# A change to a kernel

A Trainium2 kernel in raw Bass. Each change is traced through the code before it is run; then its result is given, and at the end why.

## The inputs

From the reference program:

~~~python
D_MODEL = 2048
BATCH = 1
SEQ = 256
DEPTH = 1
NSA_HEADS = 16
NSA_GROUPS = 4
NSA_HEADS_PER_GROUP = NSA_HEADS // NSA_GROUPS
NSA_HEAD_DIM = 64
NSA_ROPE_DIM = NSA_HEAD_DIM // 4
CMP_BLOCK = 32
CMP_STRIDE = 16
CMP_HIDDEN = 256
SEL_BLOCK = 64
SEL_TOPK = 16
WINDOW = 512
N_NSA_BRANCHES = 3
MLA_HEADS = 16
MLA_Q_RANK = 512
MLA_KV_RANK = 256
MLA_NOPE_DIM = 64
MLA_ROPE_DIM = 32
MLA_V_DIM = 64
PEER_HEADS = 8
PEER_N_KEYS = 128
PEER_N_EXPERTS = PEER_N_KEYS * PEER_N_KEYS
PEER_QUERY_DIM = 256
PEER_TOPK = 16
PEER_TOKEN_BLOCK = 128
N_BRANCHES = 2
ROPE_THETA = 500000.0
NORM_EPS = 1e-6
Q_BLOCK = 128
SEL_Q_BLOCK = 32
NEG_INF = -1e30
FORCE_BONUS = 1e4
IN_SIZES = (NSA_HEADS * NSA_HEAD_DIM,
            N_NSA_BRANCHES * 2 * NSA_GROUPS * NSA_HEAD_DIM,
            N_NSA_BRANCHES * NSA_HEADS,
            MLA_Q_RANK,
            MLA_KV_RANK,
            MLA_ROPE_DIM,
            N_BRANCHES * D_MODEL)
IN_COLS = sum(IN_SIZES)
~~~

The reference program's inputs, by name, type and shape:

~~~text
x: float32 [1, 256, 2048]
c: float32 [1, 2048]
positions: int32 [1, 256]
ada_w: float32 [1, 2048, 12288]
ada_b: float32 [1, 12288]
attn_pre_g: float32 [1, 2048]
attn_post_g: float32 [1, 2048]
w_in: float32 [1, 2048, 7504]
cmp_pe: float32 [1, 2, 32, 64]
cmp_w1: float32 [1, 2, 2048, 256]
cmp_b1: float32 [1, 2, 256]
cmp_w2: float32 [1, 2, 256, 64]
mla_q_norm_g: float32 [1, 512]
mla_w_q_up: float32 [1, 512, 1536]
mla_kv_norm_g: float32 [1, 256]
mla_w_kv_up: float32 [1, 256, 2048]
w_branch_nsa: float32 [1, 1024, 2048]
w_branch_mla: float32 [1, 1024, 2048]
w_out: float32 [1, 2048, 2048]
ffn_pre_g: float32 [1, 2048]
ffn_post_g: float32 [1, 2048]
peer_w_q: float32 [1, 2048, 2048]
peer_sub_keys: float32 [1, 8, 2, 128, 128]
peer_u: float32 [1, 16384, 2048]
peer_v: float32 [1, 16384, 2048]
~~~

## The kernel

This version passes the check below. Parts that the changes do not touch are left out, as marked.

~~~python
from contextlib import ExitStack
import numpy as np
import concourse.bass as bass
from concourse import mybir
ALU = mybir.AluOpType
ACT = mybir.ActivationFunctionType
AX_X = mybir.AxisListType.X
F32 = mybir.dt.float32
F32R = mybir.dt.float32r
I32 = mybir.dt.int32
U32 = mybir.dt.uint32
P = 128
D = 2048
SEQ = 256
NT = SEQ // P
KD = D // P
NC = 512
HEADS, GROUPS, HD = 16, 4, 64
# ... lines 19 to 22 left out
NCMP = (SEQ - CB) // CS + 1
# ... lines 24 to 34 left out
NSA_SCALE = HD ** -0.5
MLA_SCALE = MD ** -0.5
PH, NK, TOPK = 8, 128, 16
RING = 8
RING0 = 5
BATCH = 4
# ... lines 41 to 48 left out
class Chain:
    def __init__(self, eng, sem):
        self.eng, self.sem, self.n, self.i, self.step = eng, sem, 0, None, 0
    def did(self, ins):
        ins.then_inc(self.sem, 1)
        self.n += 1
        return ins
    def wait(self):
        self.eng.wait_ge(self.sem, self.n if self.i is None else self.i * self.step + self.n)
    def link(self, ins):
        self.did(ins)
        self.wait()
# ... lines 61 to 65 left out
def build(nc, x, c, positions, ada_w, ada_b, attn_pre_g, attn_post_g, w_in, cmp_pe, cmp_w1, cmp_b1, cmp_w2,
          mla_q_norm_g, mla_w_q_up, mla_kv_norm_g, mla_w_kv_up, w_branch_nsa, w_branch_mla, w_out,
          ffn_pre_g, ffn_post_g, peer_w_q, peer_sub_keys, peer_u, peer_v, out):
    mod_dram = nc.dram_tensor("mod_rows", [4, D], F32).ap()
# ... lines 70 to 79 left out
    with ExitStack() as ctx:
# ... lines 81 to 110 left out
        gates = at(o_g, NT, 2, D)
        x_tok = at(o_g, NT, D)
        X0 = at(o_g + 16 * KW, NT, D)
        ada_ring = at(o_e, ADA_SLOTS, D)
        mod_const = at(o_f, 3, KD)
        mod_cols = at(o_f + KW, 2, KD)
        acc = at(o_c, D)
# ... lines 118 to 155 left out
        merged = [at(o_a, D), at(o_e + 24 * KW, D)]
        mergedT = [at(o_a + 8 * KW, KD, P), at(o_f + 16 * KW, KD, P)]
        y, h2T = merged, mergedT
        X = [at(o_g, D), at(o_g + 16 * KW, D)]
        h2 = [at(o_g + 8 * KW, D), at(o_g + 24 * KW, D)]
        gate_a_row = [at(o_c, D), at(o_f + 24 * KW, D)]
        scale_f_row, shift_f_row = at(o_e, D), at(o_e + 8 * KW, D)
        ys = at(o_f + 8 * KW, D)
# ... lines 164 to 168 left out
        sk_raw = at(o_i, 2 * PH, P)
        skT = at(o_p + 19 * KW, 2 * PH, NK)
        ada_late = at(o_p + 19 * KW, D)
        scores = [at(o_i, PH, 2 * NK), at(o_e + 24 * KW, PH, 2 * NK)]
        gate_f_row = at(o_f + 8 * KW, D)
# ... lines 174 to 178 left out
        sq_junk = at(o_s, NC)
        early_u = [o_f, o_c, o_e, o_e + 8 * KW, o_a]
        early_v = [o_w + 8 * KW, o_w + 16 * KW, o_w + 24 * KW, o_w, o_a + 8 * KW]
        Urow0 = [at(o, D) for o in early_u]
        Vrow0 = [at(o, D) for o in early_v]
        first_free = (PH * TOPK) % RING0
        slots_u = [o_p, o_p + 8 * KW, o_p + 16 * KW] + early_u[first_free:] + early_u[:first_free]
        slots_v = [o_f + 16 * KW, o_f + 24 * KW, o_i] + early_v[first_free:] + early_v[:first_free]
        Urow = [at(o, D) for o in slots_u]
        slot_sem = [5, 6, 7] + [(first_free + i) % RING0 for i in range(RING0)]
        sem_base = [16 * len(range(i, PH * TOPK, RING0)) if i < RING0 else 0 for i in slot_sem]
        Vrow = [at(o, D) for o in slots_v]
# ... lines 191 to 216 left out
        ysq = sb("ysq", [P, NT, D // NC])
# ... lines 218 to 237 left out
        coef = sb("coef", [P, TOPK])
        PS = ctx.enter_context(nc.psum_tensor("PS", [P, 8, 512], F32))
        dve_done, pool_done = sem("dve_done"), sem("pool_done")
# ... lines 241 to 256 left out
        rope_ready, q_roped, kdup_ready, y_sum = sem("rope_ready"), sem("q_roped"), sem("kdup_ready"), sem("y_sum")
# ... lines 258 to 287 left out
        u_in = [sem(f"u_in{i}") for i in range(RING)]
        v_in = [sem(f"v_in{i}") for i in range(RING)]
        u0_free, v0_free = sem("u0_free"), sem("v0_free")
        u_free, v_free = sem("u_free"), sem("v_free")
        gelu_ready, coef_ready, diag_ready, y_ready = sem("gelu_ready"), sem("coef_ready"), sem("diag_ready"), sem("y_ready")
        y_scaled, sq_done = sem("y_scaled"), sem("sq_done")
        out_ready, out_stored = sem("out_ready"), sem("out_stored")
        MAIN = (2, 3, 4, 0, 1, 5)
        QTRS = D // NC
        STEPS = tuple((k, 2) for k in range(0, KD, 2))
# ... lines 298 to 301 left out
        for q, (k0, s) in enumerate(STEPS):
            early = s if q == len(STEPS) - 1 else s // 2
            FIRST += [(q, WIDE45, k0 + k) for k in range(s)] + [(q, WIDE23, k0 + k) for k in range(early)]
            FIRST += [(q, TAILS, k0 + k) for k in range(0, s, 2)] + [(q, WIDE23, k0 + k) for k in range(early, s)]
        FIRST_TILES = len(FIRST)
        def first_done(q, kind):
            return max(m + 1 for m, f in enumerate(FIRST) if f[0] == q and f[1] == kind)
        CH_QUP, CH_KVUP, CH_GATE = HEADS * MD // NC, HEADS * 2 * MN // NC, 8
        TAIL0 = len(MAIN) * NC
        TAIL = GM0 - TAIL0
        W_C3, W_C4, W_CMP, W_G0 = 40, 48, 56, 64
        W_QUP = W_G0 + 6 * 8
        W_KVUP = W_QUP + CH_QUP * 2
        W_G5 = W_KVUP + CH_KVUP
        W_BR = W_G5 + 2 * 8
        GATES = (0, 6, 1, 2, 3, 4, 5, 7)
        MIX = 3 * 4 * 8
        def w2_landed(i):
            return 16 * (len(range(i % W2SLOTS, W_BR + MIX, WSLOTS)) + i // W2SLOTS + 1)
        def gate_tile(c_):
            return W_G0 + 8 * c_ if c_ < 6 else W_G5 + 8 * (c_ - 6)
        TB_H = 8
        TURN_AT = (20, 22, 36, 38)
        Q_AT = ((73, 82, MIX, MIX + 2), (82, 88, MIX, MIX + 2))
        SC_AT = ((74, 85, MIX + 1, MIX + 3), (85, 91, MIX + 1, MIX + 3))
# ... lines 327 to 334 stand in the diff
        LAG = 4
        SLOTS = PH * TOPK + LAG
        FIRST1 = 5
        MIX1 = FIRST1 + 2 * UNITS + 8
        def unit_slot(n):
            return FIRST1 + (2 * n if n <= NSA_UNITS else 2 * n + 4)
        def head_slot(p, hh):
            return unit_slot(NSA_UNITS + p) - 2 + hh if p else FIRST1 + hh
        NORM = MIX1 + 63 // 2
        H2_SLOT = NORM + 7
        def mix_slot(i):
            if i < 64:
                return MIX1 + i // 2
            return H2_SLOT + 1 + (i - 64) // 2 if i < MIX else H2_SLOT + 17 + i - MIX
        TOPK_AT, GEXP_AT = (1, 4, 7, 10), 8
        V_BEFORE = {10: 0, 11: 0, 12: 0, 13: 1, 14: 2, 15: 2, 16: 2}
        DOTS_AT = {6: (6, 7, 8, 9), 7: (), 8: (10,), 9: (11,), 10: (12,), 11: (), 12: (13,), 13: ()}
        EARLY_V = (MIX, MIX + 1, MIX + 2)
        ROW0 = 2 * KD
        RMS_X, RMS_LAT, RMS_Y, RMS_X1, RMS_F = 0, 2, 6, 8, 10
        def first_acc(q):
            c0, n = q % 2 * 2 * NC, STEPS[q][1] * P
            return acc[:, c0:c0 + 2 * n]
        ADA_FIRST = [(q, j, 4 * 2 // s) for q, (k0, s) in enumerate(STEPS) for j in range(0, KD, 4 * 2 // s)]
# ... lines 359 to 370 left out
        def _(sp):
            for t in range(NT):
                sp.dma_start(X0[:, t, :], x_v[:, t, :]).then_inc(x_in, 16)
            def load(m, src, cols=NC):
                if m >= WSLOTS:
                    sp.wait_ge(w_used, m - WSLOTS + 1)
                sp.dma_start(wring[:, m % WSLOTS, :, 0:cols], src).then_inc(w_landed[m % WSLOTS], 16)
# ... lines 378 to 380 left out
            for m, (q, kind, k) in enumerate(FIRST):
                sp.wait_ge(ada_used, 1 + m * 4 // 5)
                if kind == TAILS:
                    load(m, win_v[:, k:k + 2, TAIL0:GM0], TAIL)
                else:
                    if m >= WSLOTS:
                        sp.wait_ge(w_used, m - WSLOTS + 1)
                    c0 = (MAIN[0] if kind == WIDE23 else MAIN[2]) * NC
                    sp.dma_start(wide[:, m % WSLOTS, :], win_v[:, k, c0:c0 + 2 * NC]).then_inc(w_landed[m % WSLOTS], 16)
            load_chunk(W_C3, MAIN[3] * NC)
            load_chunk(W_C4, MAIN[4] * NC)
            for k in range(8):
                m = W_CMP + k
                sp.wait_ge(w_used, m - WSLOTS + 1)
                sp.dma_start(w1ring[:, m % WSLOTS, :, :],
# ... lines 396 to 405 left out
            def mix_src(i):
                stage, half, k = i // 32, i // 16 % 2, i % 16
                cols = slice(half * 2 * NC, (half + 1) * 2 * NC)
# ... lines 409 to 411 left out
            def mod_row(dst, k, landed):
                sp.dma_start(dst, mod_dram[k, :].partition_broadcast(P)).then_inc(landed, 16)
            for i in range(MIX):
                m = W_BR + i
                sp.wait_ge(w_used, m - WSLOTS + 1)
                if QUERIES <= i < QUERIES + NARROW:
                    n, k = (i - QUERIES) // 8, 2 * ((i - QUERIES) % 8)
                    sp.dma_start(wring[:, m % WSLOTS, :, :], wpq_v[:, k:k + 2, n * NC:(n + 1) * NC]).then_inc(
                        w_landed[m % WSLOTS], 16)
                else:
                    sp.dma_start(wide[:, m % WSLOTS, :], mix_src(i)).then_inc(w_landed[m % WSLOTS], 16)
                if i == 7:
                    sp.wait_ge(ada_cols, len(STEPS) + 4)
                    sp.wait_ge(mod_stored, 16)
                    mod_row(gate_a_row[0], 0, row_in[0])
                if i == 15:
                    sp.wait_ge(mod_stored, 16 * 4)
                    sp.dma_start(sk_raw, peer_sub_keys.rearrange("l h s n d -> n (l h s) d")).then_inc(sk_in, 16)
                    mod_row(scale_f_row, 2, scale_in)
                if i == 23:
                    mod_row(shift_f_row, 1, shift_in)
                    sp.wait_ge(weighed, UNITS)
                    sp.dma_start(shift_k[0:4, :, :], mod_dram[1, :].rearrange("(a b d) -> b a d", a=4, b=4)).then_inc(shift_in, 16)
                if i == 39:
                    sp.wait_ge(merged_ready, 4)
                    sp.dma_start(X[0], x_v[:, 0, :]).then_inc(x2_in[0], 16)
            sp.wait_ge(weighed, 2 * UNITS)
            sp.dma_start(mod_rows[0:16, :], mod_dram[0:4, :].rearrange("k (n c) -> (k n) c", n=4)).then_inc(row_in[1], 16)
            for i in range(MIX):
                if i >= W2SLOTS:
                    sp.wait_ge(w2_used, i - W2SLOTS + 1)
                sp.dma_start(wide2[:, i % W2SLOTS, :], mix_src(i)).then_inc(w_landed[i % W2SLOTS], 16)
                if i == 39:
# ... lines 445 to 450 stand in the diff
                sp.wait_ge(out_ready, k + 2)
                sp.dma_start(out_v[:, 1, cols], X[1][:, cols]).then_inc(out_stored, 16)
            sp.wait_ge(out_stored, 16 * (1 + D // NC))
        @block.gpsimd
        def _(pool):
            ch = Chain(pool, pool_done)
            def ada_first(n):
                if n >= ADA_SLOTS:
                    pool.wait_ge(ada_used, n - ADA_SLOTS + 1)
                q, j, rows_ = ADA_FIRST[n]
                k0, s = STEPS[q]
                place = ada_ring[:, n % ADA_SLOTS, :].rearrange("p (j s n) -> p j s n", j=rows_, s=2)
                for seg in range(2):
                    c0 = seg * D + k0 * P
                    pool.dma_start(place[:, :, seg, :], ada_v[:, j:j + rows_, c0:c0 + s * P]).then_inc(
                        ada_in[n % ADA_SLOTS], 16)
            def ada_row(r):
                seg, j = 2 + r // KD, r % KD
                if r == ADA_NSA + 2:
                    pool.wait_ge(lat_act, 2)
                    pool.wait_ge(lat_dve, 1)
                elif r > ADA_NSA + 2:
# ... lines 473 to 475 left out
                pool.dma_start(ada_place(r), ada_v[:, j, seg * D:(seg + 1) * D]).then_inc(
# ... lines 477 to 483 left out
            ch.n = 5
            ch.wait()
# ... lines 486 to 498 left out
            def twice(dst, src, ready):
                for copy in range(2):
                    pool.tensor_copy(dst[:, :, copy, :], src.rearrange("p (g d) -> p g d", g=GROUPS)).then_inc(ready, 1)
# ... lines 502 to 525 left out
            ch.did(pool.memset(vz, 0.0))
            ch.did(pool.memset(vcz, 0.0))
# ... lines 528 to 531 left out
            ch.wait()
            for b in range(2):
                ch.did(pool.tensor_copy(vz[:, b, :, HD:2 * HD],
                                        v_keep[:, 0, b, :].rearrange("p (g d) -> p g d", g=GROUPS)))
            for odd in range(2):
                half = slice(HD * odd, HD * odd + HD)
                ch.wait()
                for b in range(2):
                    ch.did(pool.memset(kz[half, b, :, 1 - odd, :], 0.0))
                    ch.did(pool.tensor_copy(kz[half, b, :, odd, :], kT[half, b, :, 0:P]))
            for j in range(4):
                rows32, odd = slice(32 * j, 32 * j + 32), j % 2
                ch.wait()
                ins = pool.tensor_copy(vcz[rows32, :, j // 2, HD * odd:HD * odd + HD], vc[rows32, :, :])
                ch.did(ins) if j < 3 else ins.then_inc(vkeep_ready, 1)
            for r in range(KD + 8, 4 * KD):
                ada_row(r)
            def take(u, now):
                pool.wait_ge(idx_ready, u + 1)
                pool.sem_inc(pool_passed, 1)
                pool.tensor_copy(idx_now[:, now, :], idx_next[:, :]).then_inc(idx_taken, 1)
                pool.wait_ge(idx_taken, u + 2)
                pool.sem_inc(pool_passed, 1)
# ... lines 555 to 557 left out
            def u_row0(i):
# ... lines 559 to 563 left out
                elif i == 0:
                    pool.wait_ge(merged_ready, 4)
                elif i == 1:
                    pool.wait_ge(y_mul, 4)
                elif i == 4:
# ... lines 569 to 572 left out
            def v_row0(i):
                if i >= RING0:
                    pool.wait_ge(v0_free, i - RING0 + 1)
# ... lines 576 to 579 left out
            for i in range(PH * TOPK):
# ... lines 581 to 584 left out
            def batch(r, now, b, tab, first):
                ring, free, landed = (Urow, u_free, u_in) if tab is u_tab else (Vrow, v_free, v_in)
                if not first or b >= 2:
                    pool.wait_ge(free, r * TOPK + ((b + 1) * BATCH - RING))
                pool.sem_inc(pool_passed, 1)
                for e in range(b * BATCH, (b + 1) * BATCH):
                    if first and 3 <= e < RING:
                        pool.wait_ge(u0_free if tab is u_tab else v0_free, PH * TOPK - RING + e + 1)
                    fetch(tab, ring[e % RING], now, e, landed[slot_sem[e % RING]])
                    if first and tab is u_tab and e < RING0:
                        v_row0(PH * TOPK - RING0 + e)
            ORDER = ((u_tab, 0), (u_tab, 1), (v_tab, 0), (u_tab, 2), (v_tab, 1), (u_tab, 3), (v_tab, 2), (v_tab, 3))
            LAST_ORDER = ORDER[:5] + ((v_tab, 2), (u_tab, 3), (v_tab, 3))
            def unit(r, now, first=False, last=False):
                take(r + PH, now)
                if first:
                    pool.wait_ge(w2_used, MIX)
                    pool.wait_ge(sc_in, 8)
                for tab, b in LAST_ORDER if last else ORDER:
                    batch(r, now, b, tab, first)
            unit(0, 0, first=True)
            with pool.Fori(0, PH // 2 - 1) as i:
                for k in range(2):
# ... lines 608 to 617 stand in the diff
                act.dma_start(ccol[:, :], c.rearrange("o (p j) -> (o p) j", p=P)).then_inc(c_in, 16)
            with nc.allow_non_contiguous_dma("a few hundred words"):
                act.dma_start(pos_i[:, :], positions.rearrange("o (t p) -> p (o t)", p=P)).then_inc(small_in, 16)
            act.dma_start(cmp_rows[0:32, :], cmp_pe.rearrange("l s (i e) d -> (l s i) (e d)", e=2)).then_inc(small_in, 16)
            act.dma_start(cmp_rows[32:32 + 2 * KD, :], ada_b[0, 0:2 * D].rearrange("(k n) -> k n", n=P)).then_inc(small_in, 16)
            act.dma_start(cmp_rows[32 + 2 * KD:32 + 3 * KD, :],
                          attn_pre_g.rearrange("l (k n) -> (l k) n", n=P)).then_inc(small_in, 16)
            act.wait_ge(c_in, 16)
            nc.scalar.activation(csil[:, :], ccol[:, :], ACT.Silu).then_inc(silu_ready, 1)
            def root(n, col, cnt):
                act.wait_ge(msq_ready, n)
                nc.scalar.activation(rstd[:, col:col + cnt], msq[:, col:col + cnt], ACT.Sqrt).then_inc(root_ready, 1)
            act.wait_ge(x_in, 16 * NT)
            act.wait_ge(idx_taken, 1)
            act.wait_ge(rows_set, 3)
            for t in range(NT):
                ins = nc.scalar.activation(x_tok[:, t, :], X0[:, t, :], ACT.Square, scale=float(D) ** -0.5,
                                           accum_out=msq[:, RMS_X + t:RMS_X + t + 1])
            ins.then_inc(msq_ready, 1)
            act.wait_ge(msq_ready, 1)
            nc.scalar.activation(rstd[:, RMS_X:RMS_X + NT], msq[:, RMS_X:RMS_X + NT], ACT.Sqrt, bias=eps[:, 0:1]).then_inc(
                root_ready, 1)
            act.wait_ge(xr_ready, 1)
            for t in range(NT):
                nc.scalar.activation(x_tok[:, t, :], X0[:, t, :], ACT.Copy, scale=rstd[:, t:t + 1]).then_inc(xn_ready, 1)
            for n, (q, t) in enumerate(TURNS):
# ... lines 644 to 666 left out
            def part_copy(q, kind):
                act.wait_ge(w_used, first_done(q, kind))
                cols = slice(0, NC) if kind == WIDE45 else slice(NC, NC + TAIL)
# ... lines 670 to 689 left out
            for k in range(4):
                act.dma_start(mod_bias[k:P:32, :],
                              ada_b[0, (2 + k) * D:(3 + k) * D].rearrange("(k n) -> k n", k=4)).then_inc(modrow_in, 16)
# ... lines 693 to 725 left out
            nc.scalar.activation(csc, csc, ACT.Exp, scale=NSA_SCALE).then_inc(cexp_ready, 1)
# ... lines 727 to 735 left out
            def softmax_exp(t, n):
                r, K = n % 2, (t + 1) * P
                act.wait_ge(nmax_ready, t * UNITS + n + 1)
                for hh in range(2):
                    part = s_prob[t][:, r, hh * K:(hh + 1) * K]
                    ins = nc.scalar.activation(part, part, ACT.Exp, bias=nmax[:, r, hh:hh + 1],
                                               scale=NSA_SCALE if n < NSA_UNITS else MLA_SCALE,
                                               accum_out=ssum[:, r, hh:hh + 1])
# ... lines 744 to 815 left out
            def y_square(t, n):
# ... lines 817 to 822 left out
                nc.scalar.activation(sq_y, PS[:, 4 + n, :], ACT.Square, scale=float(D) ** -0.5,
                                     accum_out=sums[:, 0, n:n + 1]).then_inc(y_sq, 1)
            def gated_square(n):
                act.wait_ge(y_mul, n + 1)
                act.wait_ge(y_sq, n + 1)
                nc.scalar.activation(sq_y, y[0][:, n * NC:(n + 1) * NC], ACT.Square, scale=float(D) ** -0.5,
                                     accum_out=sums[:, 1, n:n + 1]).then_inc(y_gsq, 1)
# ... lines 830 to 847 left out
            def fetch(src):
                nc.scalar.copy(sst.rearrange("p s n -> p (s n)"), src).then_inc(sst_ready, 1)
            def gate_exp(u):
                act.wait_ge(top_ready, u + 1)
                nc.scalar.activation(gate_e[:, :], top[:, 2, :], ACT.Exp, bias=gate_s[:, 0:1],
                                     accum_out=gate_s[:, 1:2]).then_inc(gexp_ready, 1)
# ... lines 854 to 872 left out
            def diags(cols):
                for e in cols:
                    nc.scalar.activation(diag[e % 8], ident[:, :], ACT.Copy, scale=coef[:, e:e + 1]).then_inc(diag_ready, 1)
            def dots_activated(b):
                cols = slice(b % 4 * BATCH, b % 4 * BATCH + BATCH)
                act.wait_ge(u0_free, (b + 1) * BATCH)
                nc.scalar.activation(act_g[:, cols], dots[:, cols], ACT.Gelu_apprx_tanh).then_inc(gelu_ready, 1)
            for n in range(4):
                if n == 2:
# ... lines 882 to 886 left out
                    diags(range(BATCH))
# ... lines 888 to 912 left out
            def second_projections(s):
                for half in range(2):
                    if s == mix_slot(4 * half):
                        gate_row_out(half, gate_a_row[1], half + 1)
                    if s == mix_slot(GATE_F_AT[half]):
                        gate_row_out(half, gate_f_row, half + 3)
# ... lines 919 to 931 left out
                if s == NORM + 3:
                    act.wait_ge(x1_ready[1], 1)
                    nc.scalar.activation(h2[1], X[1], ACT.Square, scale=float(D) ** -0.5,
                                         accum_out=msq[:, RMS_X1:RMS_X1 + 1]).then_inc(norm_in, 1)
                if s == NORM + 5:
                    root(6, RMS_X1, 1)
                if s == H2_SLOT:
                    for g in range(4):
                        h2_out(1, g)
            for s in range(SLOTS):
                u, b = s // TOPK, s // BATCH
                if s % TOPK == 0 and 0 < u < PH:
                    act.wait_ge(idx_ready, u + 1)
                    if u == 1:
                        act.wait_ge(sc_out, 4)
                    if u + 1 == PH:
                        act.wait_ge(sc_out, 5)
                    fetch(scores[(u + 1) // PH][:, (u + 1) % PH, :])
                if s % BATCH == 0 and b > 1:
                    act.wait_ge(coef_ready, b)
                    if b > 2:
                        act.wait_ge(v0_free, (b - 2) * BATCH)
                    diags(range((b - 1) % 4 * BATCH, (b - 1) % 4 * BATCH + BATCH))
                if s < MIX1:
                    second_attention(s)
                second_projections(s)
                if s % TOPK == GEXP_AT and u < PH:
# ... lines 959 to 975 stand in the diff
                    act.wait_ge(idx_ready, r + (PH + 1))
                    if first:
                        act.wait_ge(sc_out, 8)
                    fetch(scores[1][:, 1, :] if first else scores[1][:, bass.ds(r + 1, 1), :].rearrange("p a n -> p (a n)"))
                for b in range(TOPK // BATCH):
                    cols = slice(b * BATCH, (b + 1) * BATCH)
                    act.wait_ge(u_free, r * TOPK + (b + 1) * BATCH)
                    nc.scalar.activation(act_g[:, cols], dots[:, cols], ACT.Gelu_apprx_tanh).then_inc(gelu_ready, 1)
                    if b == 2 and not last:
                        gate_exp(r + (PH + 1))
                    if first and b < 2:
                        act.wait_ge(v0_free, PH * TOPK - RING + (b + 1) * BATCH)
# ... lines 988 to 996 stand in the diff
            with act.Fori(0, PH - 2) as r:
# ... lines 998 to 1004 stand in the diff
            def tile_ready(m):
                pe.wait_ge(w_landed[m % WSLOTS], 16 * (m // WSLOTS + 1))
            def products(bank, m, w, k, lhs, ktiles, cols=NC):
                kk = 2 * w + k
                for t in range(NT):
                    ins = nc.tensor.matmul(PS[:, bank + t, 0:cols], lhs[:, kk, t * P:(t + 1) * P],
                                           wring[:, m % WSLOTS, k, 0:cols], start=(kk == 0), stop=(kk == ktiles - 1))
                return ins
            def chunk(bank, m, lhs, ktiles, cols=NC, part=None):
                for w in part or range(ktiles // 2):
                    tile_ready(m + w)
                    for k in range(2):
                        ins = products(bank, m + w, w, k, lhs, ktiles, cols)
                    ins.then_inc(w_used, 1)
            def column_sums(k):
                pe.wait_ge(ada_used, ROW0 + KD * (k + 1))
                if k:
                    pe.wait_ge(mod_ready, k)
                for n in range(4):
                    ins = nc.tensor.matmul(PS[32 * n:32 * n + 32, MOD_BANK[k], :], ones[:, 0:32], acc[:, n * NC:(n + 1) * NC],
                                           start=True, stop=True)
                ins.then_inc(ada_cols, 1)
            pe.wait_ge(consts, 7)
            pe.wait_ge(pool_done, 5)
            for n, (q, t) in enumerate(TURNS):
# ... lines 1030 to 1049 left out
            for q, (kq, s) in enumerate(STEPS):
                for m, (_, kind, k0) in enumerate(FIRST):
# ... lines 1052 to 1061 left out
                    for t in range(NT):
# ... lines 1063 to 1070 left out
                        elif ahead and s == 2:
# ... lines 1072 to 1102 left out
            for h in range(2):
                for s in range(2):
                    rows60 = slice(64 * s, 64 * s + GROUPS * NCMP)
# ... lines 1106 to 1181 left out
            def score(t, n):
# ... lines 1183 to 1188 left out
                for hh in range(2):
# ... lines 1190 to 1194 left out
                    if n < NSA_UNITS:
                        g, odd = n // 4, n // 2 % 2
                        half = slice(HD * odd, HD * odd + HD)
# ... lines 1198 to 1213 left out
            def weigh(t, n):
# ... lines 1215 to 1227 left out
                elif n < NSA_UNITS:
# ... lines 1229 to 1231 left out
                    for hh in range(2):
                        head = slice(32 * (odd + 2 * hh), 32 * (odd + 2 * hh) + 32)
# ... lines 1234 to 1380 left out
            def mix(t, i):
# ... lines 1382 to 1402 left out
                if stage == 0:
                    a, lhs, first, last = i // 8, oT[t], k % 8 == 0, k % 8 == 7
                else:
                    a, lhs, first, last = 2 + i // 16, mergedT[t] if stage == 1 else h2T[t], k == 0, k == 15
# ... lines 1407 to 1428 left out
                for b in range(2):
                    ins = nc.tensor.matmul(PS[:, 4 + a % 2 * 2 + b, :], lhs[:, k, :], tile[:, b * NC:(b + 1) * NC],
                                           start=first, stop=last)
# ... lines 1432 to 1459 left out
            def v_row0(i):
                pe.wait_ge(v_in[i % RING0], 16 * (i // RING0 + 1))
                pe.wait_ge(diag_ready, i + 1)
# ... lines 1463 to 1465 left out
                ins.then_inc(v0_free, 1)
# ... lines 1467 to 1486 left out
            for s in range(SLOTS):
                if s < MIX1:
                    second_attention(s)
                if s == MIX1:
                    pe.wait_ge(o_out, 2 * OUTS)
                for i in range(MIX + 4):
                    if mix_slot(i) == s:
                        if i in (0, 4):
                            gate_row(i // 4)
                        if i in GATE_F_AT:
                            pe.wait_ge(mtr_out, 8)
                            gate_row(GATE_F_AT.index(i), 3)
                        if i == 48:
                            pe.wait_ge(row_out, 4)
                        mix(1, i)
                if s == NORM + 4:
                    pe.wait_ge(y_mul, 8)
                    ffn_row(2)
                if s == NORM + 6:
                    pe.wait_ge(row_out, 5)
                    ffn_row(1)
                if s == H2_SLOT:
                    pe.wait_ge(h2_ready[1], 1)
                    for g in range(4):
                        turn_h2(g)
# ... lines 1512 to 1524 stand in the diff
            pe.wait_ge(sc_out, 8)
            unit(0, first=True)
            with pe.Fori(0, PH - 2) as r:
                unit(r + 1)
            unit(PH - 1, last=True)
        @block.vector
        def _(dve):
            v = nc.vector
            ch = Chain(dve, dve_done)
            link = ch.link
            v.memset(mod_gain, 1.0).then_inc(rows_set, 1)
            v.memset(mod_bias, 0.0).then_inc(rows_set, 1)
            v.memset(rstd[:, 0:1], 0.0).then_inc(idx_taken, 1)
            def mean_square(col, src, junk):
                return v.tensor_tensor_reduce(junk, src, src, 1.0 / src.shape[-1], EPS, ALU.mult, ALU.add,
                                              msq[:, col:col + 1])
            def inverse_root(n, col, cnt):
                dve.wait_ge(root_ready, n)
                link(v.reciprocal(rstd[:, col:col + cnt], rstd[:, col:col + cnt]))
            v.memset(eps[:, :], EPS).then_inc(rows_set, 1)
            def x_scales():
                dve.wait_ge(root_ready, 1)
                v.reciprocal(rstd[:, RMS_X:RMS_X + NT], rstd[:, RMS_X:RMS_X + NT]).then_inc(xr_ready, 1)
            dve.wait_ge(silu_ready, 1)
            def modulate(q):
# ... lines 1550 to 1553 left out
                cols, c0 = slice(k0, k0 + s), 2 * k0
                dve.wait_ge(ada_cols, q + 1)
                ch.did(v.tensor_tensor(mod_cols[:, 0, cols], PS[:, 6, c0:c0 + s], mod_const[:, 0, cols], ALU.add))
# ... lines 1557 to 1565 left out
            for n, (q, j0, rows_) in enumerate(ADA_FIRST):
# ... lines 1567 to 1571 left out
                for k in range(rows_):
                    j, w = j0 + k, ada_ring[:, n % ADA_SLOTS, k * wid:(k + 1) * wid]
                    if j:
                        if k == 0:
                            dve.wait_ge(ada_used, n)
                        else:
                            ch.wait()
# ... lines 1579 to 1582 left out
                    ch.did(ins) if k < rows_ - 1 else ins.then_inc(ada_used, 1)
# ... lines 1584 to 1597 left out
            for k in range(16):
                f = float(np.float32(500000.0) ** np.float32(-k * (2.0 / MROPE)))
# ... lines 1600 to 1607 left out
            link(v.tensor_scalar(ang[:, 1, :], ang[:, 0, :], float(np.pi / 2), None, ALU.add))
            link(v.tensor_scalar(ang[:, 2, :], ang[:, 1, :], float(np.pi), -float(TWO_PI), ALU.is_gt, ALU.mult))
# ... lines 1610 to 1633 left out
            def rope(c0, heads, done):
                for t in range(NT):
                    src = proj[:, t, c0:c0 + heads * HD].rearrange("p (h d) -> p h d", d=HD)
                    sin = sincos[:, 0, t, 0:16:2].unsqueeze(1).to_broadcast([P, heads, H8])
                    cos = sincos[:, 1, t, 0:16:2].unsqueeze(1).to_broadcast([P, heads, H8])
                    ins = rotate(src[:, :, 0:H8], src[:, :, H8:NROPE], [ropeT[:, k, t, 0:heads, :] for k in range(4)], sin, cos)
# ... lines 1640 to 1690 left out
            for s in range(2):
                rows60 = slice(64 * s, 64 * s + GROUPS * NCMP)
# ... lines 1693 to 1697 left out
            for h in range(2):
                src = PS[:, 7, h * P:h * P + GROUPS * NCMP].rearrange("p (g b) -> p g b", g=GROUPS)
                for copy in range(4):
                    ins = v.tensor_copy(cmpHrep[:, h, :, copy, 0:NCMP], src)
# ... lines 1702 to 1706 left out
            for odd in range(2):
                half = slice(HD * odd, HD * odd + HD)
# ... lines 1709 to 1730 left out
            for n, (c0, cnt) in enumerate(((CQ0, MQ), (CKV0, MKV))):
                for t in range(NT):
                    link(mean_square(RMS_LAT + 2 * n + t, proj[:, t, c0:c0 + cnt], lat_junk[:, 0:cnt]))
            dve.sem_inc(msq_ready, 1)
# ... lines 1735 to 1743 left out
            for n, (c0, cnt, g_row) in enumerate(((CQ0, MQ, qg_row), (CKV0, MKV, kvg_row))):
# ... lines 1745 to 1764 left out
            def mask_max(t, n):
# ... lines 1766 to 1769 left out
                dve.sem_inc(dve_passed, 1)
# ... lines 1771 to 1817 left out
            def merge(t, a):
# ... lines 1819 to 1823 left out
                for k in range(2):
                    cols = slice((2 * half + k) * NC, (2 * half + k + 1) * NC)
# ... lines 1826 to 1828 left out
                if b:
                    dve.wait_ge(br_out, 4 * t + a + 1)
                    for k in range(2):
                        cols = slice((2 * half + k) * NC, (2 * half + k + 1) * NC)
                        v.tensor_tensor(merged[t][:, cols], merged[t][:, cols], mtmp[:, k, :], ALU.add).then_inc(merged_ready, 1)
            def y_gated(t, n):
                cols = slice(n * NC, (n + 1) * NC)
# ... lines 1836 to 1841 left out
            def cross(n):
                cols = slice(n * NC, (n + 1) * NC)
                dve.wait_ge(y_mul, n + 1)
                link(v.tensor_tensor_reduce(cross_junk, X[0][:, cols], y[0][:, cols], 1.0 / D, 0.0, ALU.mult, ALU.add,
                                            sums[:, 2, n:n + 1]))
            def scaled(n):
                cols = slice(n * NC, (n + 1) * NC)
                ch.did(v.tensor_tensor(ys[:, cols], y[0][:, cols], scale_f_row[:, cols], ALU.mult))
# ... lines 1850 to 1855 left out
            ch.did(v.tensor_tensor(h2[0], X[0], scale_f_row, ALU.mult))
# ... lines 1857 to 1874 left out
            def h2_part(g):
                cols = slice(g * NC, (g + 1) * NC)
# ... lines 1877 to 1885 left out
            ch.wait()
            h2_part(2)
            ch.wait()
# ... lines 1889 to 1897 left out
            def settled():
                ch.wait()
                dve.sem_inc(dve_passed, 1)
            def top16(row, values, work):
                ch.did(v.max(top[:, row, 0:8], values))
                settled()
                v.max_index(topi[:, row, 0:8], top[:, row, 0:8], values)
                ch.did(v.match_replace(work, top[:, row, 0:8], values, -3e38))
                settled()
                ch.did(v.max(top[:, row, 8:16], work))
                settled()
                ch.did(v.max_index(topi[:, row, 8:16], top[:, row, 8:16], work))
                settled()
            def topk_parts(u):
                def halves(s):
                    if s == 0:
                        dve.wait_ge(idx_taken, u + 1)
                        dve.wait_ge(sst_ready, u + 1)
                        dve.sem_inc(dve_passed, 1)
                    top16(s, sst[:, s, :], stmp[:, 0:NK])
                def candidates():
                    link(v.tensor_tensor(cand, top[:, 0, :].unsqueeze(2).to_broadcast([P, TOPK, TOPK]),
                                         top[:, 1, :].unsqueeze(1).to_broadcast([P, TOPK, TOPK]), ALU.add))
                    dve.sem_inc(dve_passed, 1)
                    top16(2, cand.rearrange("p a b -> p (a b)"), stmp)
                    v.tensor_scalar(gate_s[:, 0:1], top[:, 2, 0:1], -1.0, None, ALU.mult).then_inc(top_ready, 1)
                def experts():
                    ch.did(v.tensor_scalar(ab_u[:, 0, :], topi[:, 2, :], 4, None, ALU.logical_shift_right))
                    ch.did(v.tensor_scalar(ab_u[:, 1, :], topi[:, 2, :], TOPK - 1, None, ALU.bitwise_and))
                    link(v.tensor_copy(topf[:, :, :], topi[:, 0:2, :]))
                    link(v.tensor_copy(ab_f[:, :, :], ab_u[:, :, :]))
                    link(v.tensor_tensor(onehot, ab_f[:, :, :].unsqueeze(3).to_broadcast([P, 2, TOPK, TOPK]),
                                         iota_f[:, :].unsqueeze(1).unsqueeze(1).to_broadcast([P, 2, TOPK, TOPK]),
                                         ALU.is_equal))
                    link(v.tensor_tensor(onehot, onehot, topf[:, :, :].unsqueeze(2).to_broadcast([P, 2, TOPK, TOPK]),
                                         ALU.mult))
                    link(v.tensor_reduce(i12[:, :, :], onehot, AX_X, ALU.add))
                    v.scalar_tensor_tensor(out=idx_next[:, :], in0=i12[:, 0, :], scalar=float(NK), in1=i12[:, 1, :],
                                           op0=ALU.mult, op1=ALU.add).then_inc(idx_ready, 1)
                    dve.wait_ge(gexp_ready, u + 1)
                    link(v.reciprocal(gate_s[:, 2:3], gate_s[:, 1:2]))
                    link(v.tensor_scalar(gate_next[:, :], gate_e[:, :], gate_s[:, 2:3], None, ALU.mult))
                return [lambda: halves(0), lambda: halves(1), candidates, experts]
            TOPK_STEPS = 22
            def coefs(u, b):
                cols = slice(b * BATCH, (b + 1) * BATCH)
                dve.wait_ge(gelu_ready, u * 4 + (b + 1))
                v.tensor_tensor(coef[:, cols], act_g[:, cols], gate_now[:, cols], ALU.mult).then_inc(coef_ready, 1)
# ... lines 1946 to 1968 stand in the diff
                yt = PS[:, 4 * t:4 * t + 4, :].rearrange("p a b -> p (a b)")
                link(v.scalar_tensor_tensor(out=yt, in0=yt, scalar=rstd[:, RMS_F + t:RMS_F + t + 1], in1=gate_f_row,
                                            op0=ALU.mult, op1=ALU.mult))
                v.tensor_tensor(X[t], X[t], yt, ALU.add).then_inc(out_ready, 1)
            for part in topk_parts(0):
                part()
            def second_attention(s):
                for n in range(UNITS):
                    if s == unit_slot(n) + 1:
                        mask_max(1, n)
                    if s == unit_slot(n) + 2:
                        normalise(1, n)
            def second_projections(s):
                for n in range(4):
                    if s == mix_slot(8 * n + 7):
                        merge(1, n)
                    if s == mix_slot(47 + 16 * (n // 2)):
                        y_gated(1, n)
                if s == NORM + 1:
                    dve.wait_ge(y_sq, 8)
                    link(v.tensor_reduce(msq[:, RMS_Y:RMS_Y + 1], sums[:, 0, :], AX_X, ALU.add))
                    v.tensor_scalar(msq[:, RMS_Y:RMS_Y + 1], msq[:, RMS_Y:RMS_Y + 1], EPS, None, ALU.add).then_inc(msq_ready, 1)
# ... lines 1991 to 2008 left out
            def coefs(u, b):
                cols = slice(b * BATCH, (b + 1) * BATCH)
                dve.wait_ge(gelu_ready, u * 4 + (b + 1))
                v.tensor_tensor(coef[:, cols], act_g[:, cols], gate_now[:, cols], ALU.mult).then_inc(coef_ready, 1)
            def dot0(i):
                dve.wait_ge(u_in[i % RING0], 16 * (i // RING0 + 1))
                row = Urow0[i % RING0]
                v.tensor_tensor_reduce(row, row, h2[0], 1.0, 0.0, ALU.mult, ALU.add,
                                       dots[:, i % TOPK:i % TOPK + 1]).then_inc(u0_free, 1)
            for s in range(SLOTS):
                u, e = s // TOPK, s % TOPK
                if u < PH:
# ... lines 2021 to 2029 left out
                second_projections(s)
                if u < PH:
                    if e in TOPK_AT:
                        parts[TOPK_AT.index(e)]()
                    if e % BATCH == BATCH - 1:
                        coefs(u, e // BATCH)
            def batch(r, b):
                for e in range(b * BATCH, (b + 1) * BATCH):
                    dve.wait_ge(u_in[slot_sem[e % RING]], r * 32 + (sem_base[e % RING] + 16 * (e // RING + 1)))
                    row = Urow[e % RING]
                    v.tensor_tensor_reduce(row, row, h2[1], 1.0, 0.0, ALU.mult, ALU.add,
                                           dots[:, e:e + 1]).then_inc(u_free, 1)
            def unit(r, first=False, last=False):
                if first:
                    dve.wait_ge(coef_ready, PH * 4)
                link(v.tensor_copy(gate_now[:, :], gate_next[:, :]))
                parts = [] if last else topk_parts(r + (PH + 1))
                for b in range(TOPK // BATCH):
                    batch(r, b)
                    if parts:
                        parts[b]()
                    coefs(r + PH, b)
                    if first and b == 2:
# ... lines 2053 to 2065 stand in the diff
                unit(r + 1)
                ch.leave(PH - 2)
            unit(PH - 1, last=True)
            finish(1)
_INS = ["x", "c", "positions", "ada_w", "ada_b", "attn_pre_g", "attn_post_g", "w_in", "cmp_pe", "cmp_w1", "cmp_b1",
        "cmp_w2", "mla_q_norm_g", "mla_w_q_up", "mla_kv_norm_g", "mla_w_kv_up", "w_branch_nsa", "w_branch_mla", "w_out",
        "ffn_pre_g", "ffn_post_g", "peer_w_q", "peer_sub_keys", "peer_u", "peer_v"]
def kernel(**inputs):
    import numpy as _np
    import concourse.bacc as _bacc
    from concourse import mybir as _mybir
    from concourse.bass_utils import run_bass_kernel_spmd as _run
    nc = _bacc.Bacc("TRN2", target_bir_lowering=False, num_devices=1)
    arrays, args = {}, []
    for name in _INS:
        a = _np.ascontiguousarray(inputs[name])
        arrays[f"in_{name}_dram"] = a
        args.append(nc.dram_tensor(f"in_{name}_dram", a.shape, _mybir.dt.from_np(a.dtype), kind="ExternalInput").ap())
    out = nc.dram_tensor("out_0_dram", (1, SEQ, D), _mybir.dt.float32, kind="ExternalOutput").ap()
    build(nc, *args, out)
    r = _run(nc, [arrays], core_ids=[0])
    return r.results[0]["out_0_dram"]
~~~

## The check

Each version is built for the chip and then run in the instruction-level simulator with its race detector on. The run must end, and the outputs must be finite and agree with the reference within bounds. A version can fail by a data race, a semaphore race, a deadlock, NaN or inf, wrong values, a read of memory that it has not written, or a refusal by the build. The simulator fills memory that was never written with NaN and refuses most reads of bytes that still belong to an earlier tile.

## Change 1, to the kernel above

~~~diff
--- before.py
+++ after.py
@@ -327,8 +327,7 @@
         QUERIES, NARROW = 64, 16
         GATE_F_AT = (40, 44)
         LAST_OUT = 4
-        LAST_PE, LAST_DVE = tuple(range(TOPK - 3)) + (TOPK - 1,), (TOPK - 3, TOPK - 2)
-        POOL_GATED = 3
+        SHARED, HALF = TOPK - BATCH, D // 2
         NSA_UNITS = PAIRS * 2
         UNITS = NSA_UNITS + PAIRS
         OUTS = GROUPS + PAIRS
@@ -445,6 +444,7 @@
                     sp.wait_ge(merged_ready, 8)
                     sp.dma_start(X[1], x_v[:, 1, :]).then_inc(x2_in[1], 16)
             sp.wait_ge(out_ready, 1)
+            sp.wait_ge(v_free, (PH - 1) * TOPK + SHARED + 3)
             sp.dma_start(out_v[:, 0, :], X[0]).then_inc(out_stored, 16)
             for k in range(D // NC):
                 cols = slice(k * NC, (k + 1) * NC)
@@ -608,10 +608,10 @@
                     unit(i * 2 + 1 + k, 1 - k)
             unit(PH - 1, 1, last=True)
             pool.wait_ge(row_out, 4)
-            for k in range(POOL_GATED):
+            for k in range(2, 4):
                 cols = slice(k * NC, (k + 1) * NC)
-                pool.wait_ge(y_sum, k + 1)
-                pool.tensor_tensor(Urow[2][:, cols], Urow[0][:, cols], gate_f_row[:, cols], ALU.mult).then_inc(y_scaled, 1)
+                pool.wait_ge(y_sum, k - 1)
+                pool.tensor_tensor(Urow[2][:, cols], Urow[1][:, cols], gate_f_row[:, cols], ALU.mult).then_inc(y_scaled, 1)
         @block.scalar
         def _(act):
             with nc.allow_non_contiguous_dma("a few hundred words"):
@@ -959,17 +959,24 @@
                     gate_exp(u + 1)
                 if s % BATCH == BATCH - 1 and b and u < PH:
                     dots_activated(b)
-            def e_squares(t):
-                if t == 0:
-                    act.wait_ge(v0_free, PH * TOPK)
-                for k in range(D // NC):
-                    if t:
-                        act.wait_ge(y_sum, k + 1)
-                    if 4 * t + k:
-                        act.wait_ge(sq_done, 4 * t + k)
-                    nc.scalar.activation(sq_junk, Urow[0][:, k * NC:(k + 1) * NC] if t else PS[:, k, :], ACT.Square, scale=float(D) ** -0.5,
-                                         accum_out=ysq[:, t, k:k + 1]).then_inc(sq_done, 1)
-                act.wait_ge(sq_done, 4 * t + 4)
+            def e_square(n, src, t, k):
+                if n:
+                    act.wait_ge(sq_done, n)
+                nc.scalar.activation(sq_junk, src, ACT.Square, scale=float(D) ** -0.5,
+                                     accum_out=ysq[:, t, k:k + 1]).then_inc(sq_done, 1)
+            def first_squares():
+                act.wait_ge(v0_free, PH * TOPK)
+                for k in range(4):
+                    e_square(k, PS[:, k, :], 0, k)
+                act.wait_ge(sq_done, 4)
+                act.sem_inc(y_ready, 1)
+            def last_squares():
+                act.wait_ge(y_sum, 1)
+                e_square(4, Urow[1][:, HALF:HALF + NC], 1, 2)
+                for k in range(2):
+                    act.wait_ge(v_free, PH * TOPK + k)
+                    e_square(5 + k, PS[:, 4 + k, :], 1, k)
+                act.wait_ge(sq_done, 7)
                 act.sem_inc(y_ready, 1)
             def unit(r, first=False, last=False):
                 if not last:
@@ -988,9 +995,9 @@
                     else:
                         act.wait_ge(v_free, r * TOPK + ((b + 1) * BATCH - RING))
                     act.wait_ge(coef_ready, r * 4 + (PH * 4 + b + 1))
-                    diags([e for e in range(b * BATCH, (b + 1) * BATCH) if not last or e in LAST_PE])
+                    diags(range(b * BATCH, (b + 1) * BATCH))
                     if first and b == 1:
-                        e_squares(0)
+                        first_squares()
                     if first and b == 2:
                         root(7, RMS_F, 1)
             unit(0, first=True)
@@ -998,7 +1005,7 @@
                 unit(r + 1)
             unit(PH - 1, last=True)
             nc.scalar.activation(msq[:, 15:16], eps[:, :], ACT.Sqrt)
-            e_squares(1)
+            last_squares()
             root(8, RMS_F + 1, 1)
         @block.tensor
         def _(pe):
@@ -1512,13 +1519,13 @@
                 if s >= LAG + len(EARLY_V):
                     v_row0(s - LAG)
             def unit(r, first=False, last=False):
-                for n, e in enumerate(LAST_PE if last else range(TOPK)):
+                for e in range(TOPK):
                     pe.wait_ge(v_in[slot_sem[e % RING]], r * 32 + (sem_base[e % RING] + 16 * (e // RING + 1)))
-                    pe.wait_ge(diag_ready, r * TOPK + (PH * TOPK + n + 1))
-                    for k in range(4):
+                    pe.wait_ge(diag_ready, r * TOPK + (PH * TOPK + e + 1))
+                    for k in range(2 if last and e >= SHARED else 4):
                         ins = nc.tensor.matmul(PS[:, 4 + k, :], diag[e % 8], Vrow[e % RING][:, k * NC:(k + 1) * NC],
                                                start=(first and e == 0), stop=False, skip_group_check=True)
-                        if last and e == LAST_PE[-1] and k < 3:
+                        if last and e == TOPK - 1 and k == 0:
                             ins.then_inc(v_free, 1)
                     ins.then_inc(v_free, 1)
             pe.wait_ge(q_nat, 8)
@@ -1946,23 +1953,24 @@
             def finish(t):
                 dve.wait_ge(row_out, 4)
                 if t:
-                    for k in range(D // NC):
-                        cols = slice(k * NC, (k + 1) * NC)
-                        dve.wait_ge(v_free, (PH - 1) * TOPK + len(LAST_PE) + k)
-                        v.tensor_tensor(Urow[0][:, cols], PS[:, 4 + k, :], Urow[1][:, cols], ALU.add).then_inc(y_sum, 1)
-                    dve.wait_ge(y_sum, D // NC)
-                    ch.did(v.tensor_tensor(Urow[2][:, POOL_GATED * NC:], Urow[0][:, POOL_GATED * NC:],
-                                           gate_f_row[:, POOL_GATED * NC:], ALU.mult))
+                    dve.wait_ge(y_sum, 2)
+                    ch.did(v.tensor_tensor_reduce(Urow[0][:, 3 * NC:], Urow[1][:, 3 * NC:], Urow[1][:, 3 * NC:], 1.0 / D, 0.0,
+                                                  ALU.mult, ALU.add, ysq[:, 1, 3:4]))
+                    dve.wait_ge(sq_done, 6)
+                    ch.did(v.tensor_tensor(Urow[2][:, 0:NC], PS[:, 4, :], gate_f_row[:, 0:NC], ALU.mult))
+                    ch.wait()
                 dve.wait_ge(y_ready, t + 1)
                 link(v.tensor_reduce(msq[:, RMS_F + t:RMS_F + t + 1], ysq[:, t, :], AX_X, ALU.add))
                 v.tensor_scalar(msq[:, RMS_F + t:RMS_F + t + 1], msq[:, RMS_F + t:RMS_F + t + 1], EPS, None,
                                 ALU.add).then_inc(msq_ready, 1)
+                if t:
+                    ch.did(v.tensor_tensor(Urow[2][:, NC:2 * NC], PS[:, 5, :], gate_f_row[:, NC:2 * NC], ALU.mult))
                 inverse_root(7 + t, RMS_F + t, 1)
                 if t:
                     for k in range(D // NC):
                         cols = slice(k * NC, (k + 1) * NC)
-                        if k < POOL_GATED:
-                            dve.wait_ge(y_scaled, k + 1)
+                        if k >= 2:
+                            dve.wait_ge(y_scaled, k - 1)
                         v.scalar_tensor_tensor(out=X[1][:, cols], in0=Urow[2][:, cols], scalar=rstd[:, RMS_F + 1:RMS_F + 2],
                                                in1=X[1][:, cols], op0=ALU.mult, op1=ALU.add).then_inc(out_ready, 1)
                     return
@@ -2053,13 +2061,21 @@
                         finish(0)
                 dve.wait_ge(coef_ready, (r + PH) * 4 + 4)
                 if last:
-                    for e in LAST_DVE:
+                    dve.wait_ge(v_free, (PH - 1) * TOPK + SHARED)
+                    for e in range(SHARED, TOPK):
                         dve.wait_ge(v_in[slot_sem[e % RING]], r * 32 + (sem_base[e % RING] + 16 * (e // RING + 1)))
-                        if e == LAST_DVE[0]:
-                            link(v.tensor_scalar(Urow[1], Vrow[e % RING], coef[:, e:e + 1], None, ALU.mult))
+                        row, so_far = Vrow[e % RING], Urow[1]
+                        if e == SHARED:
+                            link(v.scalar_tensor_tensor(out=so_far[:, HALF:], in0=row[:, HALF:], scalar=coef[:, e:e + 1],
+                                                        in1=PS[:, 6:8, :].rearrange("p a b -> p (a b)"), op0=ALU.mult, op1=ALU.add))
+                        elif e < TOPK - 1:
+                            link(v.scalar_tensor_tensor(out=so_far[:, HALF:], in0=row[:, HALF:], scalar=coef[:, e:e + 1],
+                                                        in1=so_far[:, HALF:], op0=ALU.mult, op1=ALU.add))
                         else:
-                            link(v.scalar_tensor_tensor(out=Urow[1], in0=Vrow[e % RING], scalar=coef[:, e:e + 1], in1=Urow[1],
-                                                        op0=ALU.mult, op1=ALU.add))
+                            for k in range(2, 4):
+                                cols = slice(k * NC, (k + 1) * NC)
+                                v.scalar_tensor_tensor(out=so_far[:, cols], in0=row[:, cols], scalar=coef[:, e:e + 1],
+                                                       in1=so_far[:, cols], op0=ALU.mult, op1=ALU.add).then_inc(y_sum, 1)
             unit(0, first=True)
             with dve.Fori(0, PH - 2) as r:
                 ch.enter(r, TOPK_STEPS + 1)
~~~

### Trace

1. The hunks in order.
- Constants: `LAST_PE`, `LAST_DVE`, `POOL_GATED` go; `SHARED` = 12 and `HALF` = 1024 arrive.
- SP: a new wait `v_free >= 7*16+12+3 = 127` before the store of `X[0]`.
- Pool: gates columns k = 2, 3 of `Urow[1]` into `Urow[2]`, waits `y_sum` 1, 2, and raises `y_scaled` twice.
- ACT: `e_squares` splits into `first_squares` and `last_squares`; touches `sq_junk`, `ysq`, banks 0–5, `sq_done`, `y_sum`, `v_free`, `y_ready`.
- ACT: `diags` builds all 16 diagonals in the last unit; the calls are renamed.
- PE: the last unit runs all 16 experts, and e ≥ 12 writes banks 4 and 5 only; an extra `v_free` follows k = 0 of e = 15.
- DVE `finish(1)`: squares quarter 3, reads banks 4 and 5, waits `y_sum`, `sq_done`, `y_scaled`.
- DVE last unit: sums the upper half for e = 12..15 into `Urow[1][:, HALF:]`, seeded from banks 6–7.

2. `v_free` counts. Only `pe` raises it in the printed lines. Units 0..6 give 112. In unit 7, expert e ends with 113+e, so e = 11 gives 124 and e = 14 gives 127. For e = 15, k = 0 gives 128 and k = 1 gives 129. At k = 0 only the inner `then_inc` applies, and the outer one lands on the k = 1 matmul, so no instruction carries two increments. The Trainium skill, TensorE: Matmul & The Clock Gate, states that matmuls start and end in program order, so each value names one matmul. The SP wait of 127 is met at e = 14. PE depends on no store, so this wait only delays the store.

3. `diag_ready`. PE waits `112 + 128 + e + 1`, up to 256. ACT now issues 16 diagonals in every unit, so the total is 128 + 128 = 256. Could `diag[e % 8]` be overwritten early? For r = 7, b = 3, ACT waits `v_free >= 112 + 16 - 8 = 120`, which is e = 7 finished. It then writes diag 4..7, last read by e = 4..7. That wait covers the reuse, and PE reaches 120 with diagonals from b ≤ 1 only, so no cycle forms.

4. Banks 6–7 read by DVE at e = 12. `dve.wait_ge(v_free, 124)` follows the k = 3 matmul of e = 11, the last write to bank 7, and bank 6 was written just before it. From e = 12 PE writes banks 4 and 5 only, so there is no overlap with the read. The operand is one PSUM tensor input of 1024 contiguous fp32, beside SBUF `in0` and the SBUF pointer `coef`, which is legal. `coef[:, 12:16]` is covered by `dve.wait_ge(coef_ready, (r + PH) * 4 + 4)` = 64. Does another engine read banks 6–7? ACT now reads only 4 and 5, and DVE's later reads are also 4 and 5.

5. Write to `Urow[1][:, HALF:]`. Slot 1 holds u rows e = 1 and 9. The fetch of e = 9 landed before its dot (the `u_in` wait). The dot rewrites the row in place and raises `u_free`. ACT's gelu for b = 3 waits `u_free >= 128`, `coefs` waits that gelu, and DVE waits `coef_ready` 64. All dots are therefore complete before the write. The same chain frees `Urow[0]` and `Urow[2]`. The links at e = 12, 13, 14 order each read after the previous write. At e = 15 two instructions on disjoint quarters raise `y_sum` to 1 and 2. The Trainium skill, PSUM — Partial Sum Buffer, calls the VectorE queue strict FIFO, so 1 marks quarter 2.

6. Readers of `Urow[1]`. ACT waits `y_sum >= 1` and squares columns 1024:1536. Pool k = 2 waits 1 and k = 3 waits 2. DVE waits `y_sum >= 2` before squaring 1536:2048, with junk output into `Urow[0][:, 3*NC:]`, which nobody reads any more. The stale lower half of `Urow[1]` is never read. Nothing writes `Urow[1]` after e = 15, so these are reads beside reads in SBUF.

7. `sq_done` by hand. `first_squares` gives 1..4, with the same waits as the removed t = 0 path. `e_square(4)` waits 4 and gives 5 (`ysq[1,2]`). `e_square(5)` waits `v_free >= 128` and `sq_done >= 5`, reads bank 4, and gives 6. `e_square(6)` waits 129 and 6, reads bank 5, and gives 7. The reuse of `sq_junk` is chained by these waits. Bank 4's last write is count 128. PE then still writes bank 5, a different bank.

8. Can ACT and DVE meet on one bank? The same PSUM page warns that even two reads of one bank collide.
- Bank 4: DVE waits `sq_done >= 6`, after ACT's read of bank 4 ends. That wait also implies `v_free >= 128`.
- Meanwhile ACT may read bank 5, which is a separate bank.
- Bank 5: DVE reads it after `dve.wait_ge(y_ready, 2)`. ACT raises that only after `act.wait_ge(sq_done, 7)`, so its bank 5 read and PE's write at 129 are both complete.

9. `ysq[:, 1, :]` before the reduce. Columns 0, 1, 2 come from ACT and are covered by `y_ready` 2. Column 3 comes from DVE's `tensor_tensor_reduce`, covered by the new `ch.wait()`. The scale agrees: Square with `D ** -0.5` gives x²/D, and the DVE form uses `1.0 / D` with seed 0. ACT and DVE write different words of `ysq`.

10. DVE chain counts. The new `did` and `link` calls lie in `last` and `finish(1)`, outside the `Fori`, so `TOPK_STEPS + 1` per trip is untouched. `ch.enter` and `ch.leave` are left out. Is the bank 5 product ordered before its reader? It is counted by `ch.did`, and `inverse_root` then runs `link`, whose wait covers every count so far. The bank 4 product is covered earlier by `ch.wait()`. Quarters 2 and 3 wait `y_scaled` 1 and 2. Pool's two instructions could finish per core in either order across cores, but the first completes on all cores no later than the second, as each core is in order. `gate_f_row` is covered by `row_out >= 4` on both engines.

11. Liveness at the tail. DVE needs `sq_done` 6, which needs `y_sum` 1 (raised earlier by DVE) and `v_free` 128 (needs diagonals, which need `coef_ready` 64, raised earlier). `root(8)` needs `msq_ready` 8, raised before `inverse_root(8)` waits. `out_ready` still rises to 5. No wait points back at a later instruction.

12. Values. The lower half is the sum over all 128 experts in banks 4–5. The upper half is banks 6–7 through e = 11 plus four DVE terms `coef[e] * Vrow[e % 8]`. Slots 4..7 are read by PE and DVE, and no later fetch overwrites them in the last unit. Each expert counts once per column. The groups end with `stop=False` under `skip_group_check`, and every read follows the final write of its bank.

13. Weighing. No step led to a fault. The riskiest new access is DVE's read of `PS[:, 5, :]` next to ACT's read and PE's last write of that bank, closed by `dve.wait_ge(y_ready, t + 1)` behind `act.wait_ge(sq_done, 7)`. Next is the read of banks 6–7, closed by the wait for `v_free` 124. The forecast is a pass.

Verdict before the run: it passes the check (chance of passing: 85 in 100).

### Result

The version passed the check. It also gave the right result on a Trainium2 chip.

## Why change 1 passed

A near version failed with a data race:

~~~text
PsumBankConflict: PSUM bank conflict (core 0): Activation READ(PS) and the earlier DVE READ(PS) both use PSUM bank 4, partitions 0-31, and nothing orders them: the earlier instruction is DVE instruction #1922 and engine Activation is only synchronized with DVE instructions through #1918.
Prior Instruction I-10485 : DVE TensorTensor wait:S[v_free]>=128 out=[dt.float32@arena_set+16384:[[50432, 128], [1, 512]]] in=[dt.float32@PS_set+2048:[[4096, 128], [1, 512]], dt.float32@arena_set+37632:[[50432, 128], [1, 512]]] op=AluOpType.mult  update:S[dve_done]++1
[cut]
~~~

From that version to this one:

~~~diff
--- before.py
+++ after.py
@@ -445,5 +445,5 @@
                     sp.dma_start(X[1], x_v[:, 1, :]).then_inc(x2_in[1], 16)
             sp.wait_ge(out_ready, 1)
-            sp.wait_ge(v_free, (PH - 1) * TOPK + SHARED + 1)
+            sp.wait_ge(v_free, (PH - 1) * TOPK + SHARED + 3)
             sp.dma_start(out_v[:, 0, :], X[0]).then_inc(out_stored, 16)
             for k in range(D // NC):
@@ -1957,8 +1957,6 @@
                     ch.did(v.tensor_tensor_reduce(Urow[0][:, 3 * NC:], Urow[1][:, 3 * NC:], Urow[1][:, 3 * NC:], 1.0 / D, 0.0,
                                                   ALU.mult, ALU.add, ysq[:, 1, 3:4]))
-                    for k in range(2):
-                        cols = slice(k * NC, (k + 1) * NC)
-                        dve.wait_ge(v_free, PH * TOPK + k)
-                        ch.did(v.tensor_tensor(Urow[2][:, cols], PS[:, 4 + k, :], gate_f_row[:, cols], ALU.mult))
+                    dve.wait_ge(sq_done, 6)
+                    ch.did(v.tensor_tensor(Urow[2][:, 0:NC], PS[:, 4, :], gate_f_row[:, 0:NC], ALU.mult))
                     ch.wait()
                 dve.wait_ge(y_ready, t + 1)
@@ -1966,4 +1964,6 @@
                 v.tensor_scalar(msq[:, RMS_F + t:RMS_F + t + 1], msq[:, RMS_F + t:RMS_F + t + 1], EPS, None,
                                 ALU.add).then_inc(msq_ready, 1)
+                if t:
+                    ch.did(v.tensor_tensor(Urow[2][:, NC:2 * NC], PS[:, 5, :], gate_f_row[:, NC:2 * NC], ALU.mult))
                 inverse_root(7 + t, RMS_F + t, 1)
                 if t:
~~~

The change lets ACT and DVE both read banks 4 and 5 straight from PSUM at the tail. The deciding rule comes from the Trainium skill, PSUM — Partial Sum Buffer: two engines on one bank and quadrant at once collide, reads against reads included. The message enforces the same rule.

In the near version DVE's product from `PS[:, 4 + k, :]` waited only `dve.wait_ge(v_free, PH * TOPK + k)`, 128 for k = 0. That is the `wait:S[v_free]>=128` on I-10485. ACT waits for the same count in `last_squares`, so both reads follow PE's last write and nothing orders them against each other. The ACT instruction is cut from the message, but the only printed ACT read of bank 4 behind that count is `e_square(5 + k, PS[:, 4 + k, :], 1, k)` at k = 0.

This version reads bank 4 behind `dve.wait_ge(sq_done, 6)`. `first_squares` gives 1 to 4, the `Urow[1]` square gives 5, and ACT's bank 4 square gives 6. The bank 5 product moves behind `dve.wait_ge(y_ready, t + 1)`, which ACT raises to 2 only after `act.wait_ge(sq_done, 7)`. Before the change only DVE read these banks at the tail, and ACT squared the SBUF sum. The near version on a chip: not run.

The trace in hindsight. The forecast was right. Step 8 decided it: it put DVE's bank 4 read behind `sq_done` 6 and the bank 5 read behind `y_ready` 2, and the near version's message shows the collision without the first. Step 2 rested on left-out PE lines raising no `v_free`. Step 3's count of 128 earlier diagonals rested partly on left-out ACT lines, and step 11's `msq_ready` count on the left-out earlier increments. Step 10 rested on the unseen `ch.enter` and `ch.leave`, and on an inference about Pool completion order. The run ended with right values and no race report, which settles those counts.

To carry over. To carry over: when a change gives one PSUM bank and quadrant two readers among ScalarE and VectorE, check that one read is ordered after the other's completion, directly or through a chain of waits, bank by bank; a shared wait on the last matmul orders both after the write but not against each other.
